# One transformer encoder layer with attention, pooling mix and gated feed-forward

A Trainium2 kernel in Tile, and a series of changes to it. Each change is traced through the code, then its result is given.

The kernel runs one encoder layer over 512 tokens of width 2048: attention and pooled mixing, an output product, a normalisation, then a gated feed-forward product. Float32 operands are split by the scalar and vector engines into a rounded high part and a low rest, and the tensor engine multiplies these pairs. Large products follow a seven-product block scheme; for the product with `w_up` the block sums are formed in place in `wholes` and kept in `hT` and in the `h0` to `h5` slots. `Factors` fixes the order in which weight factors are loaded into raw buffers, split into `w4` pairs and multiplied into eight shared `ps` banks. Data dependencies and slot releases are tracked from the traced accesses, and `tc.issue_after` adds explicit queue edges where a split or copy is to stand behind another instruction.

## The inputs

The reference program's inputs, by name, type and shape:

~~~text
x: float32 [1, 512, 2048]
pre_mix_g: float32 [1, 2048]
w_in: float32 [1, 2048, 4096]
rel_bias: float32 [1, 8, 257]
pool_w: float32 [1, 4, 256, 256]
pool_scale: float32 [1, 1024]
w_o: float32 [1, 2048, 2048]
post_mix_g: float32 [1, 2048]
pre_ffn_g: float32 [1, 2048]
w_up: float32 [1, 2048, 11264]
conv_w: float32 [1, 3, 11264]
conv_b: float32 [1, 11264]
w_down: float32 [1, 5632, 2048]
post_ffn_g: float32 [1, 2048]
~~~

## The kernel

This version passes the check below. Parts that the changes do not touch are left out, as marked.

~~~python
import math
from contextlib import ExitStack, nullcontext
import concourse.bass as bass
import concourse.tile as tile
from concourse import mybir
from concourse._compat import with_exitstack
from concourse.masks import make_identity
F32 = mybir.dt.float32
F32R = mybir.dt.float32r
AF = mybir.ActivationFunctionType
ALU = mybir.AluOpType
AX = mybir.AxisListType
P = 128
S = 512
D = 2048
NT = S // P
KD = D // P
CHUNK = 64
HEADS = 8
DH = 128
ATTN = HEADS * DH
WINDOWS = (2, 4, 8, 16)
F = 5632
KF = F // P
EPS = 1e-6
WARM = 9
NU = KF // 2
PLAIN = 1
CU = 4
AHEAD = 3
SCALE = 1.0 / math.sqrt(DH)
PAD = 16
WIDE = S + 64
V_PREMIX = 0
V_PREFFN = V_PREMIX + KD
V_PSCALE = V_PREFFN + KD
V_CONV = V_PSCALE + 8
V_ALL = V_CONV + 4 * 2 * KF
def f32(ap):
    return ap.bitcast(F32)
def rows(w, r0, c0, a, b):
    return w[r0:r0 + a * P, c0:c0 + b].rearrange("(a p) c -> p a c", p=P)
class Weights:
    def __init__(self, specs, load, made, ahead, raws):
        self.specs, self.load, self.made, self.ahead, self.tiles, self.used = specs, load, made, ahead, [], 0
        self.limit, self.raws, self.loaded = len(specs), raws, []
    def prefetch(self, n=None):
        self.prefetch_to(self.used + (self.ahead if n is None else n))
    def prefetch_to(self, upto):
        upto = min(self.limit, upto)
        while len(self.tiles) < upto:
            while len(self.loaded) < min(self.limit, len(self.tiles) + 1 + self.raws):
                self.loaded.append(self.load(*self.specs[len(self.loaded)]))
            self.tiles.append(self.made(*self.loaded[len(self.tiles)]))
    def get(self, name, ahead=None):
        assert self.specs[self.used][0] == name, (self.specs[self.used][0], name)
        self.used += 1
        self.prefetch(0)
        self.prefetch(ahead)
        tile_, self.tiles[self.used - 1] = self.tiles[self.used - 1], None
        return tile_
@with_exitstack
def encoder_layer(ctx: ExitStack, tc: tile.TileContext, x, xT, vecs, rel, post_mix, post_ffn,
# ... lines 64 to 66 left out
    const = ctx.enter_context(tc.tile_pool(name="const", bufs=1))
    phase = ctx.enter_context(ExitStack())
    big = phase.enter_context(tc.tile_pool(name="big", bufs=1))
    mixing = ctx.enter_context(ExitStack())
    psum = ctx.enter_context(tc.tile_pool(name="psum", bufs=8, space=bass.MemoryType.PSUM))
    dram = ctx.enter_context(tc.tile_pool(name="dram", bufs=1, space=bass.MemoryType.DRAM))
    def place(pool, n):
        pool.tile([P, n // 4], F32, tag="place", bufs=1, name="place")
    place(const, 96)
    def bank(name):
        return psum.tile([P, 512], F32, tag="ps", name=name)
    def acc8(name, which, dt=F32):
        return acc.tile([P, 2048], dt, tag="acc" + which, bufs=2, name=name)
    def raw4(name):
        return big.tile([P, 1024], F32, tag="raw", bufs=5, name=name)
    def w4(name):
        return big.tile([P, 1024], F32R, tag="w4", bufs=8, name=name)
    vec = const.tile([P, V_ALL], F32, name="vec")
    nc.sync.dma_start(vec[:, :V_CONV], vecs[:, :V_CONV])
    ident = const.tile([P, P], F32, name="ident")
    make_identity(nc, ident)
    ones = const.tile([P, 1], F32, name="ones")
    nc.vector.memset(ones, 1.0)
    early = const.tile([P, P], F32, name="early")
    nc.vector.memset(early, 0.0)
    table = const.tile([P, 1], F32, name="table")
    nc.scalar.activation(table, ones, AF.Copy)
    mhalf = const.tile([P, NT], F32, name="mhalf")
# ... lines 95 to 98 left out
    def col(v, i):
        return vec[:, v + i:v + i + 1]
    def split(hi, lo, src, scale=None):
        if scale is None:
            rounded = nc.scalar.activation(hi, src, AF.Copy)
            rest = nc.vector.tensor_sub(lo, src, f32(hi))
        else:
            rounded = nc.scalar.activation(hi, src, AF.Copy, scale=scale)
            rest = nc.vector.scalar_tensor_tensor(lo, src, scale, f32(hi), op0=ALU.mult, op1=ALU.subtract)
        split.last, split.rest = rounded.ins, rest.ins
        return rounded.ins
    def load_w(name, src, a, b):
# ... lines 111 to 115 left out
        return name, raw, n, a
    def round_w(name, raw, n, a):
        hi, lo = w4(name + "h"), w4(name + "l")
        split(hi[:, :n], lo[:, :n], raw[:, :n])
        return tuple(v[:, :n].rearrange("p (a b) -> p a b", a=a) for v in (hi, lo))
    def mm3(ps, l, r, first, last, onto=False):
        nc.tensor.matmul(ps, l[0], r[0], start=first, stop=False, skip_group_check=onto)
        low = ps if len(r[1].shape) == 2 else ps.rearrange("p (a b) -> p a b", a=2)
        nc.tensor.matmul(low, l[0], r[1], start=False, stop=False, skip_group_check=onto)
        nc.tensor.matmul(ps, l[1], r[0], start=False, stop=last, skip_group_check=onto)
    def mm2(ps, w, pairs, fresh, turned):
        def wide(kb, last):
            nc.tensor.matmul(ps, w[0][:, kb], pairs[kb][0], start=fresh and not kb, stop=last,
                             skip_group_check=not fresh)
        def narrow(kb, last):
            pair, hi = pairs[kb]
            sl = slice(hi * pair.shape[-1] // 2, (hi + 1) * pair.shape[-1] // 2)
            nc.tensor.matmul(ps[:, sl], w[1][:, kb], pair[:, sl], start=False, stop=last,
                             skip_group_check=not fresh)
        n = len(pairs)
        for step, at in ((narrow, 0), (wide, 1)) if turned else ((wide, 0), (narrow, 1)):
            for kb in range(n):
                step(kb, at == 1 and kb == n - 1)
    def new_pair(name, a, b):
        return big.tile([P, 2, a, b], F32R, tag="hT", bufs=4, name=name)
    AT = (1, 0), (2, 3)
    def new_gT():
        return [big.tile([P, 4, 4, S // 2], F32R, tag="hT", bufs=4, name=f"gT{i}") for i in range(4)]
    def g_half(gT, kb, t):
        return tuple(gT[kb // 4][:, kb % 4, at, :] for at in AT[t])
    def g_both(gT, kb):
        v = gT[kb // 4][:, kb % 4]
        return v[:, 1:3, :].rearrange("p a b -> p (a b)"), v[:, 0:4:3, :]
# ... lines 149 to 151 left out
    def g_tokens(gT, kb, t):
        return tuple(v[:, t % 2 * P:(t % 2 + 1) * P] for v in g_half(gT, kb, t // 2))
# ... lines 154 to 156 left out
    def two(v):
        return v.rearrange("p (a b) -> p a b", a=2)
    def part(w, *idx):
        return tuple(v[(slice(None),) + idx] for v in w)
# ... lines 161 to 169 left out
    def qk_specs(h):
        return [[(f"{what}{h}_{i}", w_qk[h, n, i], 8, P) for i in range(2)] for n, what in enumerate("qk")]
    VORDER = tuple(range(8)), (4, 5, 6, 7, 0, 1, 2, 3)
    def v_specs(i):
        return [(f"v{i}_{c}", w_v[i, c], 2, 512) for c in VORDER[i]]
    def u_specs(j):
        return [(f"u{j}_{i}", w_u[j, i], 8, P) for i in range(2)]
    def pm_spec(g):
        return [(f"pm{g}", pool_w[g].rearrange("(a p) c -> p a c", p=P), 2, 256)]
    WO = 1, 2, 5, 3, 6, 7, 4
    wo_sum = {i: [dram.tile([P, 8, 512], F32, name=f"wt{i}{cc}") for cc in range(2)] for i in (5, 6, 7, 4)}
# ... lines 181 to 183 left out
    def wo_specs(i, cc):
        whole = wo_sum[i][cc] if i in wo_sum else wo_block(cc, *{1: (0, 0), 2: (1, 0), 3: (1, 1)}[i])
        parts = [slice(2 * k, 2 * k + 2) for k in range(4)]
        return [(f"wo{i}_{cc}_{k}", whole[:, sl, :], 2, 512)
                for k, sl in enumerate(parts)]
    def first_block(cc, j, l):
        cs = slice(l * D // 2 + cc * S, l * D // 2 + (cc + 1) * S)
        return w_down[:2 * P * CU, cs].rearrange("(u j p) n -> p u j n", j=2, p=P)[:, :, j, :]
    READY = (0, 1), (1, 1), (0, 2)
    ready_w = {at: [dram.tile([P, CU, S], F32, name=f"rw{at[0]}{at[1]}{p}") for p in "hl"] for at in READY}
    ready_parts = [(at, j) for at in READY for j in range(2)]
    specs = v_specs(0)
    FIRST_PART = len(specs)
# ... lines 197 to 210 left out
                "m p c -> p m c"), 2, 512) for i in range(4)]
    weights = Weights(specs, load_w, round_w, 3, 2)
    weights.limit = FIRST_PART
    first_sum = {i: [dram.tile([P, CU, S], F32, name=f"t{i}{cc}") for cc in range(2)] for i in (5, 7, 6, 4)}
    def sums_in_dram():
        def pace():
            v = const.tile([P, 1], F32, tag="pace", bufs=4, name="pace")
            with tc.issue_after(split.rest):
                nc.vector.memset(v, 0.0)
            return nc.gpsimd.memset(v, 1.0).ins
        def copy(dest, source):
            if more_sums.paced:
                with tc.issue_after(pace()):
                    nc.gpsimd.dma_start(dest, source)
                return
            with tc.issue_after(load_w.last):
                nc.sync.dma_start(dest, source)
        def add(dest, source):
            with tc.issue_after(pace()) if more_sums.paced else nullcontext():
                nc.gpsimd.dma_start(dest, source, accum_op=ALU.add)
# ... lines 231 to 238 left out
                            (copy, 7, (1, 1)), (add, 7, (0, 1)), (copy, 4, 6), (add, 4, (1, 0))):
            yield from wo_step(step, i, at)
        for step, i, at in ((copy, 5, (0, 0)), (add, 5, (0, 1)), (copy, 7, (1, 1)), (copy, 6, 5),
                            (add, 7, (0, 1)), (add, 6, (1, 1)), (copy, 4, 6), (add, 4, (1, 0))):
            for cc in range(2):
                step(first_sum[i][cc], first_block(cc, *at) if type(at) is tuple else first_sum[at][cc])
                yield
    sums_step = sums_in_dram()
    def more_sums(n):
        for _ in range(n):
            next(sums_step, None)
    more_sums.paced = True
    RR = const.tile([P, 2, S], F32, name="RR")
    R, ssum = RR[:, 0, :], RR[:, 1, :]
    rt = const.tile([P, NT], F32, name="rt")
    T = S // 2
    hsum, early_x, mixing_w = (ctx.enter_context(ExitStack()) for _ in range(3))
    place(hsum.enter_context(tc.tile_pool(name="place_ph", bufs=1, side="right")), 224)
    ph = hsum.enter_context(tc.tile_pool(name="ph", bufs=1, side="right", reuse_waits="tile"))
    px = early_x.enter_context(tc.tile_pool(name="px", bufs=1, reuse_waits="tile"))
    ms = {i: ph.tile([P, 8, 2, T], F32R, tag=f"s{i}", name=f"s{i}") for i in (5, 3, 6)}
    xt = {q: px.tile([P, 4, S], F32, tag=f"x{q}", name=f"xT{q}") for q in (2, 3, 0, 1)}
# ... lines 261 to 283 left out
    zqk = [dram.tile([P, 2, S], F32, name=f"zqk{h}") for h in range(HEADS)]
    vd = [dram.tile([P, NT, 512], F32, name=f"vd{i}") for i in range(2)]
    pooled = dram.tile([P, 6, S], F32, name="pooled")
# ... lines 287 to 308 left out
    def scaled(q):
        for kb in range(4 * q, 4 * q + 4):
            v = xt[q][:, kb % 4, :]
            with tc.issue_after(last_split):
                if kb == 8:
                    nc.scalar.activation(ssum, v, AF.Square)
                else:
                    sq = px.tile([P, S], F32, tag="sq", bufs=2, name="sq")
# ... lines 317 to 321 left out
    def x_sums():
        for i in range(2):
            yield from scaled(2 + i)
            yield from scaled(i)
            a11, a21, a12, a22 = (xt[2 * k + i][:, :, t * T:(t + 1) * T] for k in range(2) for t in range(2))
            def keep(n, v):
                split(*(ms[n][:, 4 * i:4 * i + 4, p, :] for p in range(2)), v)
            nc.vector.tensor_sub(a22, a22, a21)
# ... lines 330 to 337 left out
    class Pairs:
        RAW, AHEAD = 8, 4
# ... lines 340 to 347 left out
        def load(self, k, i):
            def raw(what, tile_, m, kh):
                load_w.last = nc.sync.dma_start(tile_, w_qk[k + 1, m, kh]).ins
                self.raw[k, what] = tile_
            if i == 1:
                raw("x", raw4("wx") if not k else p0.tile([P, 1024], F32, tag="wx", bufs=3, name="wx"), 0, 0)
                raw("w", raw4("ww"), 1, 0)
            elif i == 2:
                raw("z", raw4("wz"), 0, 1)
            elif i == 5:
                raw("y", raw4("wy") if k else p0.tile([P, 1024], F32, tag="wx", bufs=3, name="wy"), 1, 1)
        def make(self, k, i):
# ... lines 360 to 374 left out
            self.made.append(tuple(v.rearrange("p (a b) -> p a b", a=8) for v in (hi, lo)))
        def prefetch(self, n):
            if n <= 0:
                return
            while self.loaded < min(len(self.order), self.used + n + self.RAW - self.AHEAD):
                self.load(*self.order[self.loaded])
                self.loaded += 1
            while len(self.made) < min(len(self.order), self.used + n):
                self.make(*self.order[len(self.made)])
            over = self.used + n - len(self.order)
            if over > 0:
                weights.prefetch_to(FIRST_PART + 1 + over)
        def get(self):
            while self.order[self.used][0] is None:
                self.used += 1
            self.used += 1
            self.prefetch(self.AHEAD)
            v, self.made[self.used - 1] = self.made[self.used - 1], None
            return v
# ... lines 394 to 396 left out
    for n, _ in enumerate(v_steps(0, psv)):
# ... lines 398 to 401 left out
        if n == 9:
# ... lines 403 to 405 left out
            p0 = mixing_w.enter_context(tc.tile_pool(name="p0", bufs=1, reuse_waits="tile"))
# ... lines 407 to 409 left out
    def z_tile():
        return p0.tile([P, 2, S], F32, tag="z", bufs=2, name="z")
# ... lines 412 to 417 left out
    BANK = {1: "a", 6: "a", 7: "a", 4: "a", 5: "g", 3: "g", 2: "d"}
    FIRST = 1, 5, 2
    TURNED = 6, 7, 4
# ... lines 421 to 426 left out
    def qk_tile(tag, n, bufs=1):
        return p0.tile([P, n, 2, T], F32, tag=tag, bufs=bufs, name=tag)
    def whole_of(v):
        return v.rearrange("p a b c -> p (a b c)")
# ... lines 431 to 462 left out
    def restore():
        for i in range(2):
            v = p0.tile([P, 1024], F32, tag="wx", bufs=3, name=f"xr{i}").rearrange("p (a b) -> p a b", a=4)
# ... lines 466 to 489 left out
    acc = mixing.enter_context(tc.tile_pool(name="acc", bufs=1, reuse_waits="tile"))
    mixT = [acc8(f"mixT{i}", "A").rearrange("p (a b) -> p a b", a=4) for i in range(2)]
    def mix(kb):
        return mixT[kb // 4][:, kb % 4, :]
    with tc.tile_pool(name="p1", bufs=2, reuse_waits="tile") as p1:
        def t512(tag, dt=F32, bufs=2):
            return p1.tile([P, S], dt, tag=tag, bufs=bufs, name=tag)
        recip = p1.tile([P, len(WINDOWS), PAD], F32, name="recip", bufs=1)
# ... lines 498 to 501 left out
        for tag, bufs in (("u", 1), ("us", 2)):
            p1.tile([P, WIDE], F32, tag=tag, bufs=bufs, name="place")
        t512("bias", bufs=2)
        for tag, dt in (("zq", F32), ("qkh", F32R), ("qkl", F32R)):
            p1.tile([P, 2, S], dt, tag=tag, bufs=1, name="place")
        pth = p1.tile([P, 1408], F32R, tag="pth", bufs=1, name="pth")
        ptl = p1.tile([P, 1408], F32R, tag="ptl", bufs=1, name="ptl")
        PT_AT, PT_Q = (0, 512, 896, 1152), (0, P, 2 * P, 2 * P)
# ... lines 510 to 527 left out
        def load_z(h):
            state["z", h] = p1.tile([P, 2, S], F32, tag="zq", bufs=1, name="zq")
            with tc.issue_after(load_w.last if h == 1 else restore.last):
                nc.sync.dma_start(state["z", h], zqk[h])
        def ready_head(h):
# ... lines 533 to 535 left out
            pair = [p1.tile([P, 2, S], F32R, tag="qk" + p, bufs=1, name="qk" + p) for p in "hl"]
# ... lines 537 to 549 left out
        def scores(h):
# ... lines 551 to 559 left out
            for t in range(NT):
# ... lines 561 to 564 left out
                nm = p1.tile([P, 1], F32, tag="st", bufs=16, name="nm")
                nc.vector.tensor_reduce(nm, s[:, :n], axis=AX.X, op=ALU.max, negate=True)
                sm = p1.tile([P, 1], F32, tag="st", bufs=16, name="sm")
                nc.scalar.activation(s[:, :n], s[:, :n], AF.Exp, bias=nm, accum_out=sm)
                rs = p1.tile([P, 1], F32, tag="st", bufs=16, name="rs")
# ... lines 570 to 572 left out
            if h + 1 < HEADS:
                load_bias(h + 1)
        def turn(h):
            probs = [state.pop(("p", h, t)) for t in range(NT)]
            pts = [bank(f"pt{h}_{k}") for k in range(3)]
            pts = [pts[0], pts[1][:, P:], pts[2][:, 2 * P:], pts[1][:, :P]]
            for k in (0, 1, 3, 2):
                for t in range(k, NT):
                    nc.tensor.transpose(pts[k][:, (t - k) * P:(t - k + 1) * P],
                                        probs[t][:, k * P:(k + 1) * P], ident)
            for k in range(NT):
                n, at = S - k * P, PT_AT[k] + k * P - PT_Q[k]
                split(pth[:, at:at + n], ptl[:, at:at + n], pts[k])
# ... lines 586 to 592 left out
        def pool_keep(g, j, ps):
            w = WINDOWS[g]
            u = p1.tile([P, WIDE], F32, tag="u", bufs=1, name="u")[:, :PAD + S]
# ... lines 596 to 598 left out
            while step < w:
                nxt = p1.tile([P, WIDE], F32, tag="us", bufs=2, name="us")[:, :PAD + S]
# ... lines 601 to 604 left out
            edge = p1.tile([P, PAD], F32, tag="uf", bufs=4, name="uf")
# ... lines 606 to 613 left out
        def pool_mix(g, keep_):
            w = weights.get(f"pm{g}")
            d = [state.pop(("pool", g, a)) for a in range(2)]
            for j in range(2):
# ... lines 618 to 620 left out
                keep_(HEADS + 2 * g + j, ps, col(V_PSCALE, 2 * g + j))
        def keep_mix(kb, ps, scale):
            nc.scalar.activation(mix(kb), ps, AF.Copy, scale=scale)
        def spill_mix(kb, ps, scale):
            if kb % 2 == 0:
                state["mx"] = raw4("mx").rearrange("p (a b) -> p a b", a=2)
# ... lines 627 to 653 left out
        def mid(h):
            def step():
                values(h)
                if h == 2:
                    scores(3)
                elif h + 2 < HEADS:
                    ready_head(h + 2)
                if h == 3:
                    v_load(1)
                more_sums(2 if h in (3, 4) else 1)
            return step
        for j in range(8):
            ps = project(f"u{j}", mid(2 if j == 0 else j + 1) if j not in (1, 7) else None)
# ... lines 667 to 685 left out
        def half(k, t):
            return [mixT[2 * k + i][:, :, t * T:(t + 1) * T] for i in range(2)]
# ... lines 688 to 712 left out
        ONTO = 6, 3, 7, 4
# ... lines 714 to 733 left out
    x2d = [dram.tile([P, D], F32, name=f"x2d{t}") for t in range(2, NT)]
    place(ctx.enter_context(tc.tile_pool(name="place", bufs=1, side="right")), 224)
    summed = ctx.enter_context(ExitStack())
    sums_pool = summed.enter_context(tc.tile_pool(name="ps", bufs=1, side="right", reuse_waits="tile"))
    p3 = mixing.enter_context(tc.tile_pool(name="p3", bufs=1, reuse_waits="tile"))
    def h8(n, name, dt=F32):
        return sums_pool.tile([P, 2048], dt, tag=f"h{n}", name=name)
    if True:
# ... lines 742 to 745 left out
        small = p3.tile([P, 64], F32, name="small")
# ... lines 747 to 752 left out
        def columns(cc):
            return slice(cc * 512, (cc + 1) * 512)
# ... lines 755 to 760 left out
        def square(v, total):
            junk = p3.tile([P, D // 2], F32, tag="junk", name="junk")
            nc.scalar.activation(junk[:, :v.shape[-1]], v, AF.Square, accum_out=total)
        def scaled(y, l, cs=slice(0, D // 2)):
            g = gain[:, l * D // 2 + cs.start:l * D // 2 + cs.stop]
            nc.vector.tensor_mul(y[:, :, cs], y[:, :, cs], g[:, None, :].to_broadcast([P, 2, cs.stop - cs.start]))
# ... lines 767 to 789 left out
        a22 = wo_left("a22", 1, 1, [acc8(f"a22{p}", "A", F32R).rearrange("p (a b) -> p a b", a=8) for p in "hl"])
        def finish(y, cc, ps, t0, l, at):
            add_out(y, cc, ps)
            for t in range(2):
                square(y[:, t, columns(cc)], ssq[:, t0 + t, at:at + 1])
            scaled(y, l, columns(cc))
        def norm(t0):
            r = rm[:, t0:t0 + 2, :]
            nc.vector.reduce_sum(r[:, :, 0], ssq[:, t0:t0 + 2, :], axis=AX.X)
# ... lines 799 to 802 left out
        def load_x(t, tile_):
            xn[t] = tile_
            nc.sync.dma_start(xn[t], x[t * P:(t + 1) * P, :])
        def x2(t0, y, l, cs):
            for t in range(2):
                v = xn[t0 + t][:, l * D // 2 + cs.start:l * D // 2 + cs.stop]
                nc.vector.scalar_tensor_tensor(v, y[:, t, cs], rm[:, t0 + t, l:l + 1], v, op0=ALU.mult, op1=ALU.add)
        def keep_x(t0, behind=None):
            for t in range(t0, t0 + 2):
                for l in range(2):
                    with tc.issue_after(behind) if behind else nullcontext():
                        square(xn[t][:, l * D // 2:(l + 1) * D // 2], ssq2[:, t, l:l + 1])
                nc.sync.dma_start(x2d[t - 2] if t >= 2 else out[t * P:(t + 1) * P, :], xn[t])
        def norm_x(t0):
            r = rn[:, t0:t0 + 2]
            nc.vector.reduce_sum(r, ssq2[:, t0:t0 + 2, :], axis=AX.X)
            nc.vector.tensor_scalar(r, r, 1.0 / D, EPS, op0=ALU.mult, op1=ALU.add)
            nc.gpsimd.tensor_tensor(r, r, mhalf[:, :2], op=ALU.pow)
        hn, wholes = {}, {}
        def quarter(k, t, i):
            return tuple(hT[2 * k + i][:, :, at, :] for at in AT[t])
        def turn_back(t0, pair, ps):
            for k in range(2):
                kb = 2 * pair + k
                for t in range(2):
                    nc.tensor.matmul(ps[:, k * T + t * P:k * T + (t + 1) * P], hn[t0 + t][:, kb * P:(kb + 1) * P],
                                     ident, start=not k and not t, stop=True, is_transpose=True,
                                     skip_group_check=True)
            v = wholes[pair // 4, t0 // 2]
            for k in range(2):
                kb = 2 * pair + k
# ... lines 834 to 837 left out
        def whole_tile(v):
            return v.rearrange("p (a b) -> p a b", a=8)
# ... lines 840 to 867 left out
                nc.vector.tensor_mul(y21[:, t, columns(cc)], ps[t], g)
        def first_half(q):
            for i in range(2):
                turn_back(0, (0, 1, 4, 5, 2, 3, 6, 7)[2 * q + i], wo_banks[4 + (2 * q + i) % 4])
        finish_last(0, wo_product(4, 0, a22, first_half))
        load_x(3, h8(0, "x3"))
        class Factors:
            RAW, AHEAD = 10, 4
            def __init__(self):
                n = 2 * NU - PLAIN
                self.alone, self.open = (1, 2, 3, n - 1), False
                place_of = {1: 0, 6: 8, 2: 2, 7: 10, 5: 4, 4: 12, 3: 6}
                begin = [(0, 1), (1, 1), (0, 2), (2, 1), (1, 2), (3, 1), (2, 2), (3, 2)]
                lone = {5: 0, 3: 2, 6: 4, 7: 6, 4: 8}
                end = [(n - 1, 5), (n - 2, 6), (n - 1, 3), (n - 1, 1), (n - 2, 7), (n - 1, 6), (n - 2, 4),
                       (n - 1, 7), (n - 1, 2), (n - 1, 4)]
                order = sorted([(1 if (k, i) == (1, 5) else 5 * k + at, k, i) for k in range(4) for i, at in lone.items()] +
                               [(18.5 + 7 * (k - 4) + at, k, i) for k in range(4, n) for i, at in place_of.items()])
                self.order = begin + [(k, i) for _, k, i in order if (k, i) not in begin + end] + end
                self.order[8:8] = [("w", q) for q in range(4 * PLAIN)]
                self.raw, self.made, self.loaded, self.used, self.early = {}, [], 0, 0, {}
            def block(self, k, m, kh):
                return w_up[(PLAIN + k) // 2, (PLAIN + k) % 2, m, kh]
            def load(self, k, i):
                def raw(what, tile_, m, kh):
                    nc.sync.dma_start(tile_, self.block(k, m, kh))
                    self.raw[k, what] = tile_
                if k == "w":
                    weights.loaded.append(weights.load(*specs[len(weights.loaded)]))
                    return
                if i == 1 and (k, "w") not in self.raw:
                    raw("w" if k in self.alone else "x", raw4("wx") if k < 4 else raw_x("wx"), 0, 0)
                elif i == 5 and k in self.alone[:3]:
                    raw("x", raw_x("wx"), 0, 0)
                    self.add(k, "x", 1, 0)
                elif i == 5 and k == self.alone[-1]:
                    raw("w", raw_x("wx"), 0, 0)
                    raw("x", raw_x("wx"), 1, 0)
                elif i == 3:
                    raw("y", raw4("wy"), 1, 1)
                elif i == 2:
                    raw("z", raw4("wz"), 0, 1)
            def add(self, k, what, m, kh):
                nc.gpsimd.dma_start(self.raw[k, what], self.block(k, m, kh), accum_op=ALU.add)
            def make(self, k, i):
                if k == "w":
                    weights.tiles.append(weights.made(*weights.loaded[len(weights.tiles)]))
                    self.made.append(None)
                elif (k, i) in self.early:
                    self.made.append(self.early.pop((k, i)))
                else:
                    self.made.append(self.parts(k, i))
            def parts(self, k, i):
                what = {1: "w" if k in self.alone else "x", 3: "y", 7: "y", 2: "z"}.get(i, "x")
                v = self.raw[k, what]
                if (k, i) == (self.alone[-1], 5):
                    nc.vector.tensor_add(v, v, self.raw[k, "w"])
                hi, lo = w4("wfh"), w4("wfl")
                split(hi, lo, v)
                if i == 1 and k not in self.alone:
                    self.add(k, "x", 1, 0)
                elif i == 5:
                    self.add(k, "x", 1, 1)
                elif i == 6:
                    self.add(k, "x", 0, 1)
                elif i == 3:
                    self.add(k, "y", 1, 0)
                return tuple(v.rearrange("p (a b) -> p a b", a=8) for v in (hi, lo))
            def prefetch(self, n):
                ahead = self.used + n + self.RAW - self.AHEAD
                ahead = ahead if self.open else min(ahead, 12)
                while self.loaded < min(len(self.order), ahead) and n > 0:
                    self.load(*self.order[self.loaded])
                    self.loaded += 1
                while len(self.made) < min(len(self.order), self.used + n):
                    self.make(*self.order[len(self.made)])
            def get(self):
                self.used += 1
                self.prefetch(0)
                self.prefetch(self.AHEAD if self.open else min(self.AHEAD - 1, 9 - self.used))
                v, self.made[self.used - 1] = self.made[self.used - 1], None
                return v
        factors = Factors()
# ... lines 951 to 958 left out
            hn[t] = acc8(f"hn{t}", "A")
        for l in range(2):
            cs = slice(l * D // 2, (l + 1) * D // 2)
            nc.scalar.activation(hn[2][:, cs], xn[2][:, cs], AF.Copy, scale=rn[:, 2:3])
            nc.vector.tensor_scalar_mul(hn[3][:, cs], xn[3][:, cs], rn[:, 3:4])
        for k in range(2):
            wholes[k, 1] = whole_tile(h8(2 + k, f"a2{k + 1}"))
    NC = (NU - 2) // CU
    H, C = S // 2, D // 2
    gd = [[dram.tile([P, CU, 2, H], F32, name=f"gd{c}_{i}") for i in range(2)] for c in range(NC)]
    gd_last = [dram.tile([P, 2, S], F32, name=f"gd{u}") for u in (NU - 2, NU - 1)]
    sums = {n: dram.tile([2 * P, C], F32, name=f"sum{n}") for n in ("11", "12", "21", "22")}
    pr = None
    later, turns = {}, {}
    def right_tile(tag, name, dt=F32R):
# ... lines 974 to 976 left out
        return pr.tile([P, CU, S], dt, tag=tag, bufs=2, name=name)
    LATER = {"raw1": 1, "wh": 2, "wl": 1}
    def raw1(name, dt=F32):
        return right_tile("raw1", name, dt)
    def right(c, cc):
        def load(j, l):
            b = later["raw2"](f"b{j}{l}") if j else raw1(f"b{j}{l}")
            r, cs = 256 * CU * c, slice(l * C + cc * S, l * C + (cc + 1) * S)
            nc.sync.dma_start(b, w_down[r:r + 256 * CU, cs].rearrange(
                "(u j p) n -> p u j n", j=2, p=P)[:, :, j, :])
            return b
        b = {}
        order = yield
        while True:
            i = order
            if (c, (cc, i)) in ready_first:
                hi, lo = right_tile("wh", "bh"), right_tile("wl", "bl")
                for v, source in zip((hi, lo), ready_w[cc, i]):
                    with tc.issue_after(first_right.part) if first_right.part else nullcontext():
                        first_right.part = nc.gpsimd.dma_start(v, source.bitcast(F32R)).ins
                order = yield hi, lo
                continue
            if c == 0:
                v = first_right(cc, i, raw1 if (ORDER0.index((cc, i)) - len(ready_first)) % 5 < 3 else later["raw2"])
            else:
                for jl in {1: (11, 12), 6: (22,), 2: (21,)}.get(i, ()):
                    b[jl] = load(jl // 10 - 1, jl % 10 - 1)
                if i == 5:
                    nc.vector.tensor_add(b[11], b[11], b[12])
                if i == 7:
                    nc.vector.tensor_add(b[12], b[22], b[12])
                if i == 6:
                    nc.vector.tensor_add(b[11], b[11], b[22])
                if i == 4:
                    nc.vector.tensor_add(b[21], b[21], b[11])
                v = b[{1: 11, 5: 11, 7: 12, 6: 11, 2: 21, 3: 22, 4: 21}[i]]
            hi, lo = right_tile("wh", "bh"), right_tile("wl", "bl")
            split(hi, lo, v)
            order = yield hi, lo
    def first_right(cc, i, ring):
        v = ring(f"t{i}")
        source = first_sum[i][cc] if i in first_sum else first_block(cc, *{2: (1, 0), 3: (1, 1)}[i])
        with tc.issue_after(first_right.last) if first_right.last else nullcontext():
            first_right.last = nc.sync.dma_start(v, source).ins
        return v
    first_right.last = first_right.part = None
    ready_first = [(0, at) for at in READY]
    ORDER = 1, 5, 6, 3, 7, 2, 4
    ORDER0 = tuple((cc, i) for i in (1, 2, 5, 6, 3, 7, 4) for cc in range(2))
    CHAIN = {1: "a", 6: "a", 7: "a", 4: "a", 5: "g", 3: "g", 2: "d"}
    ENDS = {2: "11", 3: "12", 7: "22", 4: "21"}
# ... lines 1028 to 1037 left out
    def keep_product(c, cc, i):
        ps = chains[cc, CHAIN[i]]
        def copied():
            v = later["part"]("part")
            for t in range(2):
# ... lines 1043 to 1072 left out
    def flat(v):
        return v.rearrange("p a b -> p (a b)")
    if True:
# ... lines 1076 to 1081 left out
        def holder(name):
            if name not in held:
                v = acc8(name, {"zc": "A", "m8": "A", "x01": "B", "x23": "B"}[name])
                held[name] = parts_of(v, *((512, 512, 1024) if name == "m8" else (1024, 1024)))
            return held[name]
        def new_z():
            return two(holder("zc")[0])
        def gate(u, z):
            if u == NU - 1:
                a = raw1("ca")[:, :2, :]
            else:
                a = two(holder("zc")[1])
            for j in range(2):
                taps(z[:, j, :], 2 * u + j, a[:, j, :])
            nc.scalar.activation(flat(a), flat(a), AF.Gelu_apprx_tanh)
            return a
        def product(u, g, z):
            for j in range(2):
                if u == NU - 1 and j:
                    c = raw_x("cx")[:, :S]
                else:
                    c = holder("m8")[0]
                taps(z[:, j, :], KF + 2 * u + j, c)
                nc.vector.tensor_mul(g[:, j, :], g[:, j, :], c)
            if u < NC * CU:
                for i in range(2):
                    nc.gpsimd.dma_start(gd[u // CU][i][:, u % CU, :, :], g[:, :, i * H:(i + 1) * H])
            elif u < NU - 1:
                nc.gpsimd.dma_start(gd_last[u - NC * CU], g)
            else:
                product.last = g
        def plain_z(ps):
            z = new_z()
            for j, sign in enumerate((1.0, -1.0)):
                nc.scalar.activation(z[:, j, :], ps[j], AF.Copy, scale=sign)
            return z
        T = S // 2
        hs = {}
        def h_factor(i, kb):
            if i in hs:
                return hs[i][kb // 4][:, kb % 4].rearrange("p a b -> p (a b)"), 0
            k, t = {1: (0, 0), 7: (0, 1), 2: (1, 0), 4: (1, 1)}[i]
            return hT[2 * k + kb // 4][:, kb % 4, 2 * t:2 * t + 2].rearrange("p a b -> p (a b)"), 1 - t
        def raw_x(name):
            n = raw_x.n = raw_x.n + 1
            return holder(("x01", "x23")[n // 2 % 2])[n % 2]
        raw_x.n = -1
        def h_sums():
            def keep(n, i, at, v):
                hs.setdefault(n, {})[i] = h8(at, f"h{n}{i}", F32R).rearrange("p (a b c) -> p a b c", a=4, b=2)
                split(*(hs[n][i][:, :, p, :] for p in range(2)), v)
            halves = [[wholes[k, t][:, 4 * i:4 * i + 4, :] for k in range(2) for t in range(2)] for i in range(2)]
            for i, (a11, a21, a12, a22) in enumerate(halves):
                nc.vector.tensor_sub(a22, a22, a21)
                keep(5, i, (1, 0)[i], a22)
                nc.vector.tensor_sub(a21, a11, a21)
            for i, (a11, a21, a12, a22) in enumerate(halves):
                nc.vector.scalar_tensor_tensor(a22, a22, -1.0, a11, op0=ALU.mult, op1=ALU.subtract)
                nc.vector.scalar_tensor_tensor(a12, a22, -1.0, a12, op0=ALU.mult, op1=ALU.subtract)
                keep(3, i, (3, 2)[i], a12)
            for i, (a11, a21, a12, a22) in enumerate(halves):
                keep(6, i, (4, 5)[i], a22)
            return [v[1] for v in halves]
        banks, gates = {}, {}
        zs = {}
        def pair_tile(tag, n, bufs=1):
            return p3.tile([P, n, 2, T], F32, tag=tag, bufs=bufs, name=tag)
        def wide(v):
            return v.rearrange("p a b c -> p (a b c)")
        def keep(k, i):
            if i == 1:
                banks[k, "d"] = bank(f"qd_{k}")
                keep.copied = nc.scalar.activation(banks[k, "d"], banks[k, "a"], AF.Copy).ins
            elif i == 2:
                v, d = first_parts[:, k % 4, :], banks.pop((k, "d"))
                zs[k, "1"] = v
                nc.scalar.activation(v, d[:, :T], AF.Copy)
                nc.vector.tensor_add(v, d[:, T:], v)
            elif i in (5, 3) and k < 4:
                return
            elif i == 5:
                zs[k, "5"] = raw_x("zb")[:, :S] if k == end else holder("m8")[1]
                nc.scalar.activation(zs[k, "5"], banks[k, "g"], AF.Copy)
            elif i == 6:
                m = raw_x("zm") if k == end else holder("m8")[2]
                zs[k, "m"] = m.rearrange("p (a b c) -> p a b c", a=2, b=2)
                v = wide(zs[k, "m"][:, :1])
                keep.copied = nc.scalar.activation(v, banks[k, "a"], AF.Copy).ins
                nc.vector.tensor_add(v, banks[k, "g"] if k < 4 else banks.pop((k, "g")), v)
                if k < 4:
                    nc.vector.tensor_add(v, banks.pop((k, "e")), v)
            elif i == 7:
                v = wide(zs[k, "m"][:, 1:])
                keep.copied = nc.scalar.activation(v, banks[k, "a"], AF.Copy).ins
                nc.vector.tensor_add(v, banks.pop((k, "g")) if k < 4 else zs.pop((k, "5")), v)
            elif i == 4:
                keep_all(k)
        def keep_all(k):
            one, m, a = zs.pop((k, "1")), zs.pop((k, "m")), banks.pop((k, "a"))
            z = new_z()
            nc.scalar.activation(z[:, 0, :T], one, AF.Copy)
            nc.vector.tensor_add(z[:, 1].rearrange("p (a b) -> p a b", a=2), m[:, :, 0], m[:, :, 1])
            nc.scalar.activation(z[:, 0, T:], a[:, T:], AF.Copy)
            nc.vector.tensor_add(z[:, 0, T:], a[:, :T], z[:, 0, T:])
            u, p = divmod(PLAIN + k, 2)
            if p:
                product(u, gates.pop(u), z)
            elif k in (1, 3):
                zs["late"] = u, z
            else:
                gates[u] = gate(u, z)
        def seven(k, i):
            w = factors.get()
            at = "e" if i == 3 and k < 4 else BANK[i]
            fresh = i in (1, 5) or at == "e"
            if fresh:
                banks[k, at] = bank(f"q{at}_{k}")
            mm2(banks[k, at], w, [h_factor(i, kb) for kb in range(8)], fresh, i in TURNED)
        def first_left():
            v = raw4("a").rearrange("p (u n) -> p u n", u=CU)
            nc.sync.dma_start(v, gd[0][0][:, :, 0, :])
            hi, lo = (w4(f"a{p}").rearrange("p (u n) -> p u n", u=CU) for p in "hl")
            split(hi, lo, v)
            return hi, lo
        first_parts = p3.tile([P, 4, T], F32, tag="junk", name="first_parts")
        end = factors.alone[-1]
        def start(k, i):
            seven(k, i)
            keep(k, i)
        def turn(*which):
            for pair in which:
                turn_back(2, pair, bank(f"xt{pair}"))
        for k, i in factors.order[:7]:
            start(k, i)
        turn(0, 1)
        behind_h = [(split.last, split.rest)]
        start(3, 2)
        turn(2, 3)
        behind_h.append((split.last, split.rest))
        factors.open = True
        turn(4, 5)
        ups = [bank(f"up0_{j}") for j in range(2)]
        for q in range(4):
            factors.used += 1
            factors.prefetch(0)
            with ExitStack() as behind_split:
                for ins in behind_h[q] if q < 2 else ():
                    behind_split.enter_context(tc.issue_after(ins))
                factors.prefetch((1, 2, 3, factors.AHEAD)[q])
            w = weights.get(f"w00_{q}", 0)
            for kb in range(4 * q, 4 * q + 4):
                for j in range(2):
                    mm3(ups[j], part(w, j, slice(kb % 4 * P, (kb % 4 + 1) * P)), g_both(hT, kb),
                        kb == 0, kb == KD - 1)
            more_sums(1)
            if not q:
                turn(6, 7)
            if q == 1:
                factors.early[0, 3] = factors.parts(0, 3)
                a21_11 = h_sums()
        first_z = plain_z(ups)
        rights, firsts = [right(0, cc) for cc in range(2)], []
        for r in rights:
            next(r)
        def next_first():
            cc, i = ORDER0[len(firsts)]
            r = rights[cc].send(i)
            firsts.append((firsts[0][0] if firsts else first_left(), r))
        for k, i in factors.order[8 + 4 * PLAIN:]:
            seven(k, i)
            keep(k, i)
            if (k, i) == (1, 5):
                for at in range(2):
                    split(*quarter(0, 1, at), a21_11[at])
            if (k, i) == (0, 6):
                with tc.issue_after(keep.copied):
                    gates[0] = gate(0, first_z)
            if (k, i) in ((2, 7), (5, 1)):
                u, z = zs.pop("late")
                with tc.issue_after(keep.copied):
                    gates[u] = gate(u, z)
            if (k, i) == (end, 6):
                summed.close()
                pr = ctx.enter_context(tc.tile_pool(name="pr", bufs=2, side="right", reuse_waits="tile"))
# ... lines 1266 to 1273 left out
    with tc.tile_pool(name="p4", bufs=2, reuse_waits="tile") as p4:
        def ring(tag, shape, n):
            return lambda name, dt=F32: p4.tile([P, *shape], dt, tag=tag, bufs=n, name=name)
# ... lines 1277 to 1280 left out
        product_part = later["part"] = ring("part", (2, S), 5)
        for tag, n in LATER.items():
            later[tag] = ring(tag, (CU, S), n)
        for r in (product_part, later["wh"], half_g, later["raw1"], raw2, later["wl"], scratch, slot_h, slot_l):
            r("place")
        half_g("place")
        for _ in range(3):
            slot_l("place")
        def left(c):
            def load(i):
                g = half_g(f"gc{i}")
                nc.sync.dma_start(g, gd[c][i])
                return [g[:, :, j, :] for j in range(2)]
# ... lines 1294 to 1296 left out
            while True:
# ... lines 1298 to 1311 left out
                i = yield hi, lo
        def factors():
            for c in range(NC):
                ls, made = left(c), {}
# ... lines 1316 to 1369 left out
        def row(ring_, name):
            return ring_(name).rearrange("p a b -> p (a b)")
# ... lines 1372 to 1374 left out
        def load_sum(n, t, dest):
            nc.sync.dma_start(dest, sums[n][t * P:(t + 1) * P, :])
# ... lines 1377 to 1388 left out
        def piece(tag, bufs, n=S):
            return p4.tile([P, n], F32, tag=tag, bufs=bufs, name=tag)
        parts, scaled, ssqs, befores = [[] for _ in range(NT)], [[] for _ in range(NT)], {}, {}
        def last(t, cols):
            ps = bank(f"yl{t}")[:, :cols.stop - cols.start]
            for i in range(2):
# ... lines 1395 to 1451 left out
def kernel(x, pre_mix_g, w_in, rel_bias, pool_w, pool_scale, w_o, post_mix_g,
# ... lines 1453 to 1460 left out
    def cols(v):
        return v.reshape(-1, P).T
# ... lines 1463 to 1480 left out
    for name, a in ins.items():
        a = np.ascontiguousarray(a)
        arrays[f"in_{name}"] = a
        aps.append(nc.dram_tensor(f"in_{name}", a.shape, mybir.dt.from_np(a.dtype), kind="ExternalInput").ap())
    out = nc.dram_tensor("out_0", (S, D), F32, kind="ExternalOutput").ap()
# ... lines 1486 to 1490 left out
~~~

## The check

Each version is built for the chip and then run in the instruction-level simulator with its race detector on. The run must end, and the outputs must be finite and agree with the reference within bounds. A version can fail by a data race (a PSUM bank conflict among them), a semaphore race, a deadlock, NaN or inf, wrong values, a read of memory that it has not written, or a refusal by the build. The simulator fills memory that was never written with NaN and refuses most reads of bytes that still belong to an earlier tile. Tile gives a tile its slot at its first write; tiles of one tag take their slots in the order in which the code first writes them, while other ready work may be reordered; a deadlock over slots is found when the kernel is built.

## Change 1, to the kernel above

~~~diff
--- before.py
+++ after.py
@@ -881,11 +881,12 @@
                 lone = {5: 0, 3: 2, 6: 4, 7: 6, 4: 8}
                 end = [(n - 1, 5), (n - 2, 6), (n - 1, 3), (n - 1, 1), (n - 2, 7), (n - 1, 6), (n - 2, 4),
                        (n - 1, 7), (n - 1, 2), (n - 1, 4)]
-                order = sorted([(1 if (k, i) == (1, 5) else 5 * k + at, k, i) for k in range(4) for i, at in lone.items()] +
+                order = sorted([({(1, 5): 1, (2, 5): 1.5}.get((k, i), 5 * k + at), k, i) for k in range(4) for i, at in lone.items()] +
                                [(18.5 + 7 * (k - 4) + at, k, i) for k in range(4, n) for i, at in place_of.items()])
                 self.order = begin + [(k, i) for _, k, i in order if (k, i) not in begin + end] + end
                 self.order[8:8] = [("w", q) for q in range(4 * PLAIN)]
-                self.raw, self.made, self.loaded, self.used, self.early = {}, [], 0, 0, {}
+                self.raw, self.made, self.loaded, self.used = {}, [], 0, 0
+                self.early = {}
             def block(self, k, m, kh):
                 return w_up[(PLAIN + k) // 2, (PLAIN + k) % 2, m, kh]
             def load(self, k, i):
@@ -1238,7 +1239,7 @@
                 turn(6, 7)
             if q == 1:
                 factors.early[0, 3] = factors.parts(0, 3)
-                a21_11 = h_sums()
+                h_sums()
         first_z = plain_z(ups)
         rights, firsts = [right(0, cc) for cc in range(2)], []
         for r in rights:
@@ -1250,9 +1251,6 @@
         for k, i in factors.order[8 + 4 * PLAIN:]:
             seven(k, i)
             keep(k, i)
-            if (k, i) == (1, 5):
-                for at in range(2):
-                    split(*quarter(0, 1, at), a21_11[at])
             if (k, i) == (0, 6):
                 with tc.issue_after(keep.copied):
                     gates[0] = gate(0, first_z)
~~~

The change moves factor (2, 5) up behind (1, 5) in the order and drops the step after (1, 5) that split the `a21` differences into `quarter(0, 1, at)` of `hT`. Two things are to be checked: whether `hT` holds those differences when `seven(k, 7)` reads it through `h_factor`, and whether the eight `ps` banks suffice while `(2, "g")` is open earlier.

`h_sums` fills `hs` for 5, 3 and 6 only, so `h_factor(7, kb)` reads indices 2 and 3 of `hT[0]` and `hT[1]`, which are `quarter(0, 1, 0)` and `quarter(0, 1, 1)`. The plain product has read these indices through `g_both(hT, kb)` as the second token half of the normalised input itself. The dropped `split(*quarter(0, 1, at), a21_11[at])` replaced that by the difference. `nc.vector.tensor_sub(a21, a11, a21)` still forms it, but in `wholes[0, 1]`, and the list that `h_sums()` returns is discarded. Factors (0, 5), (1, 5), (2, 5), (0, 3) and (0, 6) follow; their `seven` and `keep` write banks and `zs`. So `seven(0, 7)` multiplies by plain `a21` where the chain needs `a11 - a21`, and each later `(k, 7)` does too.

Four `"a"` banks are open when the loop starts, and `plain_z(ups)` has read both `ups`. Three `"g"` banks and `(0, "e")` make eight; `keep(0, 6)` and `keep(0, 7)` pop two before (1, 3) opens one. The banks suffice, so the run ends, with the second token half of `z` wrong.

Verdict: it gives wrong values.

Result: the version gave wrong values.

~~~text
output 0 (1, 512, 2048): relative error 7.503e-01 (under 2e-2 is asked for); farthest at (0, 316, 735): 9.657955169677734 for -23.862424850463867
~~~

## Change 2, to the kernel above

~~~diff
--- before.py
+++ after.py
@@ -881,11 +881,12 @@
                 lone = {5: 0, 3: 2, 6: 4, 7: 6, 4: 8}
                 end = [(n - 1, 5), (n - 2, 6), (n - 1, 3), (n - 1, 1), (n - 2, 7), (n - 1, 6), (n - 2, 4),
                        (n - 1, 7), (n - 1, 2), (n - 1, 4)]
-                order = sorted([(1 if (k, i) == (1, 5) else 5 * k + at, k, i) for k in range(4) for i, at in lone.items()] +
+                order = sorted([({(1, 5): 1, (2, 5): 1.5}.get((k, i), 5 * k + at), k, i) for k in range(4) for i, at in lone.items()] +
                                [(18.5 + 7 * (k - 4) + at, k, i) for k in range(4, n) for i, at in place_of.items()])
                 self.order = begin + [(k, i) for _, k, i in order if (k, i) not in begin + end] + end
                 self.order[8:8] = [("w", q) for q in range(4 * PLAIN)]
-                self.raw, self.made, self.loaded, self.used, self.early = {}, [], 0, 0, {}
+                self.raw, self.made, self.loaded, self.used = {}, [], 0, 0
+                self.early = {}
             def block(self, k, m, kh):
                 return w_up[(PLAIN + k) // 2, (PLAIN + k) % 2, m, kh]
             def load(self, k, i):
@@ -1135,13 +1136,14 @@
                 nc.vector.tensor_sub(a22, a22, a21)
                 keep(5, i, (1, 0)[i], a22)
                 nc.vector.tensor_sub(a21, a11, a21)
+                nc.vector.scalar_tensor_tensor(a22, a22, -1.0, a11, op0=ALU.mult, op1=ALU.subtract)
+                keep(6, i, (4, 5)[i], a22)
             for i, (a11, a21, a12, a22) in enumerate(halves):
-                nc.vector.scalar_tensor_tensor(a22, a22, -1.0, a11, op0=ALU.mult, op1=ALU.subtract)
                 nc.vector.scalar_tensor_tensor(a12, a22, -1.0, a12, op0=ALU.mult, op1=ALU.subtract)
-                keep(3, i, (3, 2)[i], a12)
-            for i, (a11, a21, a12, a22) in enumerate(halves):
-                keep(6, i, (4, 5)[i], a22)
-            return [v[1] for v in halves]
+            for i in range(2):
+                split(*quarter(0, 1, i), halves[i][1])
+            for i in range(2):
+                keep(3, i, (3, 2)[i], halves[i][2])
         banks, gates = {}, {}
         zs = {}
         def pair_tile(tag, n, bufs=1):
@@ -1238,7 +1240,7 @@
                 turn(6, 7)
             if q == 1:
                 factors.early[0, 3] = factors.parts(0, 3)
-                a21_11 = h_sums()
+                h_sums()
         first_z = plain_z(ups)
         rights, firsts = [right(0, cc) for cc in range(2)], []
         for r in rights:
@@ -1250,9 +1252,6 @@
         for k, i in factors.order[8 + 4 * PLAIN:]:
             seven(k, i)
             keep(k, i)
-            if (k, i) == (1, 5):
-                for at in range(2):
-                    split(*quarter(0, 1, at), a21_11[at])
             if (k, i) == (0, 6):
                 with tc.issue_after(keep.copied):
                     gates[0] = gate(0, first_z)
~~~

The change reorders `h_sums`, so that sums 6 and the split into `quarter(0, 1, i)` precede `keep(3, ...)`, and moves factor (2, 5) up behind (1, 5). Two things are to be checked: whether every read of the old contents of `quarter(0, 1, i)` and of slots `h2` and `h3` comes before their overwrite, and whether eight `ps` banks suffice with `(2, "g")` open earlier.

`quarter(0, 1, i)` is indices 2 and 3 of `hT[i]`. Its old contents are read by `g_both(hT, kb)`: `q` 0 covers `kb` 0 to 3 in `hT[0]`, `q` 1 covers 4 to 7 in `hT[1]`, and `q` 2 and 3 read only `hT[2]` and `hT[3]`. `h_sums()` stands behind the matmuls of `q` 1, so the tracked write-after-read dependency holds the new split behind them; (0, 7) reads it later. In `h2`, `a21` is last read by that split. In `h3`, `a22` is last read by `keep(6, ...)` and the second `scalar_tensor_tensor`, which does not change it. All are traced before `keep(3, ...)` takes both slots, and no edge queues them behind it.

The loop starts with four `"a"` banks, both `ups` having been read by `plain_z`. (0, 5), (1, 5) and (2, 5) make seven, and `(0, "e")` makes eight. (0, 6) leaves seven, (0, 7) six, (1, 3) makes seven, (0, 4) leaves six, (1, 6) five and (1, 7) four. (2, 3) makes five. Eight banks are never exceeded. In `w4`, (2, 5) waits for `w00_3`, whose `mm3` calls read no later pair.

Verdict: it passes the check.

Result: the version passed the check.

## Change 3, on top of change 2

~~~diff
--- before.py
+++ after.py
@@ -881,12 +881,13 @@
                 lone = {5: 0, 3: 2, 6: 4, 7: 6, 4: 8}
                 end = [(n - 1, 5), (n - 2, 6), (n - 1, 3), (n - 1, 1), (n - 2, 7), (n - 1, 6), (n - 2, 4),
                        (n - 1, 7), (n - 1, 2), (n - 1, 4)]
-                order = sorted([({(1, 5): 1, (2, 5): 1.5}.get((k, i), 5 * k + at), k, i) for k in range(4) for i, at in lone.items()] +
-                               [(18.5 + 7 * (k - 4) + at, k, i) for k in range(4, n) for i, at in place_of.items()])
+                place = {(1, 5): 1, (1, 3): 5, (2, 5): 7, (2, 3): 10, (3, 3): 12, (4, 1): 17}
+                order = sorted([(place.get((k, i), 5 * k + at), k, i) for k in range(4) for i, at in lone.items()] +
+                               [(place.get((k, i), 18.5 + 7 * (k - 4) + at), k, i) for k in range(4, n) for i, at in place_of.items()])
                 self.order = begin + [(k, i) for _, k, i in order if (k, i) not in begin + end] + end
                 self.order[8:8] = [("w", q) for q in range(4 * PLAIN)]
                 self.raw, self.made, self.loaded, self.used = {}, [], 0, 0
-                self.early = {}
+                self.early, self.behind, self.ahead = {}, {}, self.AHEAD - 1
             def block(self, k, m, kh):
                 return w_up[(PLAIN + k) // 2, (PLAIN + k) % 2, m, kh]
             def load(self, k, i):
@@ -917,7 +918,11 @@
                 elif (k, i) in self.early:
                     self.made.append(self.early.pop((k, i)))
                 else:
-                    self.made.append(self.parts(k, i))
+                    with tc.issue_after(self.behind[k, i]) if (k, i) in self.behind else nullcontext():
+                        self.made.append(self.parts(k, i))
+            def make_early(self, k, i):
+                if (k, i) not in self.order[:len(self.made)]:
+                    self.early[k, i] = self.parts(k, i)
             def parts(self, k, i):
                 what = {1: "w" if k in self.alone else "x", 3: "y", 7: "y", 2: "z"}.get(i, "x")
                 v = self.raw[k, what]
@@ -945,7 +950,7 @@
             def get(self):
                 self.used += 1
                 self.prefetch(0)
-                self.prefetch(self.AHEAD if self.open else min(self.AHEAD - 1, 9 - self.used))
+                self.prefetch(self.ahead if self.open else min(self.AHEAD - 1, 9 - self.used))
                 v, self.made[self.used - 1] = self.made[self.used - 1], None
                 return v
         factors = Factors()
@@ -960,8 +965,8 @@
             hn[t] = acc8(f"hn{t}", "A")
         for l in range(2):
             cs = slice(l * D // 2, (l + 1) * D // 2)
-            nc.scalar.activation(hn[2][:, cs], xn[2][:, cs], AF.Copy, scale=rn[:, 2:3])
-            nc.vector.tensor_scalar_mul(hn[3][:, cs], xn[3][:, cs], rn[:, 3:4])
+            for t in range(2, 4):
+                nc.vector.tensor_scalar_mul(hn[t][:, cs], xn[t][:, cs], rn[:, t:t + 1])
         for k in range(2):
             wholes[k, 1] = whole_tile(h8(2 + k, f"a2{k + 1}"))
     NC = (NU - 2) // CU
@@ -1016,9 +1021,11 @@
             order = yield hi, lo
     def first_right(cc, i, ring):
         v = ring(f"t{i}")
-        source = first_sum[i][cc] if i in first_sum else first_block(cc, *{2: (1, 0), 3: (1, 1)}[i])
+        source = first_sum[6 if i == 4 else i][cc] if i in (4, *first_sum) else first_block(cc, *{2: (1, 0), 3: (1, 1)}[i])
         with tc.issue_after(first_right.last) if first_right.last else nullcontext():
             first_right.last = nc.sync.dma_start(v, source).ins
+        if i == 4:
+            nc.gpsimd.dma_start(v, first_block(cc, 1, 0), accum_op=ALU.add)
         return v
     first_right.last = first_right.part = None
     ready_first = [(0, at) for at in READY]
@@ -1138,12 +1145,15 @@
                 nc.vector.tensor_sub(a21, a11, a21)
                 nc.vector.scalar_tensor_tensor(a22, a22, -1.0, a11, op0=ALU.mult, op1=ALU.subtract)
                 keep(6, i, (4, 5)[i], a22)
+            factors.make_early(1, 5)
             for i, (a11, a21, a12, a22) in enumerate(halves):
                 nc.vector.scalar_tensor_tensor(a12, a22, -1.0, a12, op0=ALU.mult, op1=ALU.subtract)
             for i in range(2):
                 split(*quarter(0, 1, i), halves[i][1])
             for i in range(2):
                 keep(3, i, (3, 2)[i], halves[i][2])
+                if not i:
+                    factors.make_early(0, 6)
         banks, gates = {}, {}
         zs = {}
         def pair_tile(tag, n, bufs=1):
@@ -1239,7 +1249,8 @@
             if not q:
                 turn(6, 7)
             if q == 1:
-                factors.early[0, 3] = factors.parts(0, 3)
+                factors.make_early(0, 5)
+                factors.make_early(0, 3)
                 h_sums()
         first_z = plain_z(ups)
         rights, firsts = [right(0, cc) for cc in range(2)], []
@@ -1253,6 +1264,7 @@
             seven(k, i)
             keep(k, i)
             if (k, i) == (0, 6):
+                factors.behind[0, 4], factors.ahead = keep.copied, factors.AHEAD
                 with tc.issue_after(keep.copied):
                     gates[0] = gate(0, first_z)
             if (k, i) in ((2, 7), (5, 1)):
~~~

The change reorders several factors, makes up to four early through `make_early`, scales `hn[2]` on the vector engine, and forms the `t4` block by an accumulating DMA. Two things are to be checked: whether the eight `w4` buffers can be released in the order in which the early pairs are first written, and whether `first_right` for 4 yields the sum that `first_sum[4]` held.

`w4` has `bufs=8`, four pairs. At `q` 1 `w00_2` and `w00_3` are written, then (0, 5) and (0, 3) early; these take the slots of `w00_0` and `w00_1`, whose `mm3` calls are already traced. Inside `h_sums`, (1, 5) waits for `w00_2` and (0, 6) for `w00_3`. Those products read their own pair, `hT` and `ups`, and no early pair, so both slots come free. At `q` 2 and 3 `make` only pops from `early`. The products then take (0, 5), (1, 5), (0, 3), (0, 6); only (0, 3) was written out of turn, one pair of four. (0, 4) stands behind the copy after (0, 6), whose pair is already written.

`sums_in_dram` forms block 4 as `(copy, 4, 6)` and `(add, 4, (1, 0))`, after `(add, 6, (1, 1))` completed `first_sum[6]`. `first_right` copies `first_sum[6][cc]` into `v` and accumulates the same `first_block(cc, 1, 0)`. The Trainium skill's page "DMA: Bandwidth & Descriptors" lets GpSimd accumulate, and requires a completion wait between such transfers. The tracked accesses to `v` supply it, and they order `split(hi, lo, v)` last. The new order opens and pops the `ps` banks so that at most seven are held in the loop up to (2, 4).

Verdict: it passes the check.

Result: the version passed the check.

## Change 4, on top of change 2

~~~diff
--- before.py
+++ after.py
@@ -881,7 +881,7 @@
                 lone = {5: 0, 3: 2, 6: 4, 7: 6, 4: 8}
                 end = [(n - 1, 5), (n - 2, 6), (n - 1, 3), (n - 1, 1), (n - 2, 7), (n - 1, 6), (n - 2, 4),
                        (n - 1, 7), (n - 1, 2), (n - 1, 4)]
-                order = sorted([({(1, 5): 1, (2, 5): 1.5}.get((k, i), 5 * k + at), k, i) for k in range(4) for i, at in lone.items()] +
+                order = sorted([(1 if (k, i) == (1, 5) else 5 * k + at, k, i) for k in range(4) for i, at in lone.items()] +
                                [(18.5 + 7 * (k - 4) + at, k, i) for k in range(4, n) for i, at in place_of.items()])
                 self.order = begin + [(k, i) for _, k, i in order if (k, i) not in begin + end] + end
                 self.order[8:8] = [("w", q) for q in range(4 * PLAIN)]
~~~

The change returns factor (2, 5) to its default place in `order`, after (1, 6), and leaves `h_sums` as it is. Two things are to be checked: whether the `w4` pairs, with (0, 3) made early and (0, 6) now made sooner, can each get a released slot, and whether the `ps` banks of open chains are released in time for the order that results.

`w4` holds four pairs. Positions 12 to 16 of `order` become (0, 5), (1, 5), (0, 3), (0, 6), (0, 7). Behind `w00_2` and `w00_3` the pairs are written as (0, 3) at `q` 1, (0, 5) and (1, 5) at `q` 2, and (0, 6) at `q` 3. (1, 5) waits for `w00_2` and (0, 6) for `w00_3`; their `mm3` calls read no later pair. In the loop `get` runs four positions ahead, so (0, 7) takes the slots of (0, 5), whose product needs only pairs written before. Just (0, 3) is written out of turn, which leaves three pairs to circulate. (0, 6) follows the `add` that `parts(0, 5)` traced on the same raw tile.

Four `"a"` banks are open at the loop, `plain_z` having read both `ups`. (0, 5), (1, 5) and (0, 3) make seven. (0, 6) pops `"e"` for six, (0, 7) leaves five, (1, 3) makes six, (0, 4) leaves five and (1, 6) four. Only then does (2, 5) make five; (1, 7) leaves four, (2, 3) makes five and (1, 4) leaves four. Seven of eight is the peak of this stretch.

Verdict: it passes the check.

Result: the version passed the check.
